# A change to a kernel

A Trainium2 kernel in Tile. Each change is traced through the code before it is run; then its result is given, and at the end why.

## The inputs

From the reference program:

~~~python
D_MODEL = 1024
BATCH = 1
SEQ = 512
DEPTH = 1
MOBA_HEADS = 8
MOBA_HEAD_DIM = 64
MOBA_BLOCK = 256
MOBA_TOPK = 3
MOBA_Q_CHUNK = 16
MOBA_WIDTH = MOBA_HEADS * MOBA_HEAD_DIM
DIFF_HEADS = 4
DIFF_HEAD_DIM = 64
DIFF_Q_BLOCK = 128
DIFF_WIDTH = DIFF_HEADS * 2 * DIFF_HEAD_DIM
N_BRANCHES = 2
IN_COLS = 3 * MOBA_WIDTH + 3 * DIFF_WIDTH + N_BRANCHES * D_MODEL
D_FF = -(-8 * D_MODEL // (3 * 256)) * 256
NORM_EPS = 1e-6
SUBLN_EPS = 1e-5
ALIBI_MAX_BIAS = 8.0
NEG = -1e30
CHUNK = 64
N_MEM = 256
MEM_HEADS = 4
MEM_HEAD_DIM = D_MODEL // MEM_HEADS
MIX_WIDTH = D_MODEL
HG_WIDTH = MIX_WIDTH // 2
HG_HEADS = 4
HG_HEAD_DIM = HG_WIDTH // HG_HEADS
SB_WIDTH = MIX_WIDTH - HG_WIDTH
SB_HEADS = 8
SB_HEAD_DIM = SB_WIDTH // SB_HEADS
SB_BLOCK = 128
D_FF_2 = 2816
IN_COLS_2 = 4 * HG_WIDTH + 3 * SB_WIDTH
EPS = 1e-6
_drawn_inputs = setup_inputs
def setup_inputs(seed=0):
    out = dict(first_inputs(seed))
    for name, value in second_inputs(seed + 1).items():
        if name != "x":
            out[name + "_2"] = value
    return out
def setup_inputs(seed=0):
    import zlib
    import numpy as np
    out = dict(_drawn_inputs(seed))
    spreads = {}
    factors = {'lam_q1': 8.0,
     'ffn1_norm_2': 8.0,
     'mix_norm_2': 4.5,
     'hg_gnorm_2': 8.0,
     'sb_gnorm_2': 46.897,
     'mem_q_norm_2': 8.0,
     'mem_kv_norm_2': 8.0,
     'ffn2_norm_2': 25.719}
    for name, (base, spread) in spreads.items():
        noise = np.random.default_rng([zlib.crc32(name.encode()), seed]).standard_normal(out[name].shape)
        drawn = base * np.exp(spread * noise) if base else spread * noise
        out[name] = __import__('jax').numpy.asarray(drawn.astype(out[name].dtype))
    for name, factor in factors.items():
        out[name] = (out[name] * factor).astype(out[name].dtype)
    return out
~~~

## The kernel

This version passes the check below. Parts that the changes do not touch are left out, as marked.

~~~python
# ... lines 1 to 4 stand in the diff
from concourse import mybir
from concourse.masks import make_identity
from concourse._compat import with_exitstack
F32 = mybir.dt.float32
F32R = mybir.dt.float32r
U8 = mybir.dt.uint8
AF = mybir.ActivationFunctionType
ALU = mybir.AluOpType
AX = mybir.AxisListType
P = 128
S = 512
D = 1024
KT = D // P
DFF = 2816
NF = DFF // P
BIG = 1.0e30
LN2 = math.log(2.0)
ALIBI = [2.0 ** (-8.0 * (i + 1) / 12.0) for i in range(12)]
DIFF_SLOPES = [ALIBI[i] for i in (2, 5, 8, 11)]
MOBA_SLOPES = [ALIBI[i] for i in (0, 1, 3, 4, 6, 7, 9, 10)]
# ... lines 25 to 30 stand in the diff
    ctx: ExitStack,
    tc: tile.TileContext,
    x,
    norm_mix_pre_g,
    w_in,
    w_branch_a,
    w_branch_b,
    lam_q1,
    lam_k1,
    lam_q2,
# ... lines 41 to 58 left out
    w_out_2,
# ... lines 60 to 69 left out
):
    nc = tc.nc
    V, A, G, T = nc.vector, nc.scalar, nc.gpsimd, nc.tensor
    cp = ctx.enter_context(tc.tile_pool(name="cp", bufs=1))
    sp = ctx.enter_context(tc.tile_pool(name="sp", bufs=1))
# ... lines 75 to 78 left out
    def nm(s):
        uid[0] += 1
        return f"{s}_{uid[0]}"
    def big(tag, bufs, dt=F32, cols=512):
        return sp.tile([P, cols], dt, tag=tag, bufs=bufs, name=nm(tag))
    def qt(dt=F32R):
        return big("q", 16, dt)
    def st(dt=F32R):
        return big("s", 16, dt)
    def yt(dt=F32):
        return big("y", 8, dt)
    def wt(dt=F32):
        return big("w", 20, dt)
    def acc():
        return pa.tile([P, 512], F32, tag="a", name=nm("a"))
    def aux():
        return pb.tile([P, 512], F32, tag="b", name=nm("b"))
    def col(n=4, bufs=32):
        return sp.tile([P, n], F32, tag=f"c{n}", bufs=bufs, name=nm("c"))
    def f32(t):
        return t.bitcast(F32)
    ident = cp.tile([P, P], F32, name="ident")
    make_identity(nc, ident)
    ones_c = cp.tile([P, 1], F32, name="ones_c")
# ... lines 103 to 106 left out
    def x_rows(src):
        res = {}
# ... lines 109 to 123 left out
    def gcol(name, k):
        if name == "mix_pre":
            return gain0[:, k:k + 1]
        c = offs[name] + k
        return gains[:, c:c + 1]
# ... lines 129 to 159 left out
        V.tensor_reduce(lams, lamp, axis=AX.X, op=ALU.add)
# ... lines 161 to 166 left out
    def wslab(src, kt, cols):
        res = []
        per = max(1, 1024 // cols)
        k = 0
        while k < kt:
            n = min(per, kt - k)
            raw = sp.tile([P, 1024], F32, tag="wr", bufs=3, name=nm("wr"))
            hi = sp.tile([P, 1024], F32R, tag="wh", bufs=3, name=nm("wh"))
            lo = sp.tile([P, 1024], F32R, tag="wl", bufs=3, name=nm("wl"))
            u = n * cols
            with tc.high_priority(WPRIO):
                nc.sync.dma_start(
                    raw[:, :u].rearrange("p (k c) -> p k c", c=cols),
                    src[k * P:(k + n) * P, :].rearrange("(k p) c -> p k c", p=P),
                )
                A.copy(hi[:, :u], raw[:, :u])
                V.tensor_tensor(lo[:, :u], raw[:, :u], f32(hi[:, :u]), op=ALU.subtract)
            res.append((k, n, hi[:, :u].rearrange("p (k c) -> p k c", c=cols),
                        lo[:, :u].rearrange("p (k c) -> p k c", c=cols)))
            k += n
        return res
    def mm3(ps, lh, ll, rh, rl, first, last):
        T.matmul(ps, lh, rh, start=first, stop=False)
        T.matmul(ps, lh, rl, start=False, stop=False)
        T.matmul(ps, ll, rh, start=False, stop=last)
    def slab_feat(slab, kt, act, bank=None):
        for m in range(2):
            ps = (bank or acc)()
            for (k, n, hi, lo) in slab:
                for j in range(n):
                    ah, al = act[k + j]
                    sl = slice(m * P, (m + 1) * P)
                    mm3(ps[:, :ah.shape[-1]], hi[:, j, sl], lo[:, j, sl], ah, al, k + j == 0, k + j == kt - 1)
            yield ps
    def slab_tok(slab, kt, act, ntt, cols):
        for t in range(ntt):
            if t % 2 == 0:
                bank = acc()
            ps = bank[:, (t % 2) * 256:(t % 2) * 256 + cols]
            sl = slice(t * P, (t + 1) * P)
            for (k, n, hi, lo) in slab:
                for j in range(n):
                    ah, al = act[k + j]
                    mm3(ps, ah[:, sl], al[:, sl], hi[:, j, :], lo[:, j, :], k + j == 0, k + j == kt - 1)
            yield ps
    def split(hi, lo, src, scale=None):
        if scale is None:
            A.copy(hi, src)
            V.tensor_tensor(lo, src, f32(hi), op=ALU.subtract)
        else:
            A.activation(hi, src, AF.Copy, scale=scale)
            V.scalar_tensor_tensor(lo, src, scale, f32(hi), op0=ALU.mult, op1=ALU.subtract)
    def token_sums(s_tile):
        ps = aux()
# ... lines 221 to 224 left out
        ps = aux()
# ... lines 226 to 232 left out
        V.tensor_scalar(a, sums[0], sums[1], eps, op0=ALU.add, op1=ALU.add)
# ... lines 234 to 239 left out
    class PreNorm:
# ... lines 241 to 243 left out
        def row(self, t, parts, sums=None, outs=None):
            r = rms_col(sums or [squares(p_) for p_ in parts], 1e-6)
            for u in range(2):
                o = yt() if outs is None else outs[u]
                if u == 0:
                    A.activation(o, parts[u], AF.Copy, scale=r)
                else:
                    V.tensor_scalar(o, parts[u], r, None, op0=ALU.mult)
                self.s[t, u] = o
        def operand(self):
            res = []
            for k in range(KT):
                ps = aux()
                for t in range(4):
                    T.transpose(ps[:, t * P:(t + 1) * P],
                                self.s[t, k // 4][:, (k % 4) * P:(k % 4 + 1) * P], ident)
                hh = big("h", 16, F32R)
                hl = big("h", 16, F32R)
                split(hh, hl, ps, gcol(self.g, k))
                res.append((hh, hl))
            return res
    class PostNorm:
        def __init__(self, gain, xs, outs, pre):
            self.x, self.outs, self.pre = xs, outs, pre
            self.gb = []
            for u in range(2):
                g = wt()
                nc.sync.dma_start(g, gain[:, u * 512:(u + 1) * 512].to_broadcast([P, 512]))
                self.gb.append(g)
            self.f = {}
        def add(self, t, c0, f):
            self.f.setdefault(t, []).append((c0, f, squares(f)))
        def row(self, t):
            r = rms_col([su for _, _, su in self.f[t]], 1e-6)
            sums = []
            for c0, f, _ in self.f[t]:
# ... lines 280 to 282 left out
                V.scalar_tensor_tensor(y, f, r, self.gb[u][:, o:o + w], op0=ALU.mult, op1=ALU.mult)
                V.tensor_tensor(xp, xp, y, op=ALU.add)
                sums.append(squares(xp))
            self.pre.row(t, [self.x[t, u] for u in range(2)], sums, [self.outs[t, u] for u in range(2)])
    x_d = dp.tile([S, D], F32, name="x_d")
# ... lines 288 to 294 left out
    dist = cp.tile([P, 640], F32, tag="k0", name="dist")
    G.iota(dist, pattern=[[-1, 640]], base=384, channel_multiplier=1,
           allow_small_or_imprecise_dtypes=True)
    distm = cp.tile([P, 512], F32, tag="k1", name="distm")
    G.affine_select(distm, dist[:, :512], pattern=[[-1, 512]], base=384, channel_multiplier=1,
                    compare_op=ALU.is_ge, fill=1000.0 * BIG)
    own = cp.tile([P, 384], F32, name="own")
    G.memset(own, -LN2)
    G.affine_select(own, own, pattern=[[-1, 384]], base=128, channel_multiplier=1,
                    compare_op=ALU.is_ge, fill=BIG)
    W1 = w_in[0]
    def halves_of(ps, scale=None, tag="q"):
        hi, lo = big(tag, 16, F32R), big(tag, 16, F32R)
        split(hi, lo, ps, scale)
        return hi, lo
    def proj(W, c0):
        return slab_feat(wslab(W[:, c0:c0 + 256], KT, 256), KT, h)
# ... lines 312 to 333 stand in the diff
            if g % 2 == 0:
                hi, lo = big(tag, 16, F32R), big(tag, 16, F32R)
            sl = slice((g % 2) * 256, (g % 2) * 256 + 256)
            split(hi[:, sl], lo[:, sl], ps)
            for m in range(2):
                o = (g % 2) * 256 + m * P
                res[m].append((hi[:, o:o + P], lo[:, o:o + P]))
        return res
    def qk3(ps, q, k, hs, qs, ks):
        mm3(ps, q[0][hs, qs], q[1][hs, qs], k[0][hs, ks], k[1][hs, ks], True, True)
    def softmax_rows(pt, bias, ps, su):
        mn = col(1)
        V.tensor_tensor_reduce(out=pt, in0=bias, in1=ps, scale=1.0, scalar=3.0e38,
                               op0=ALU.add, op1=ALU.min, accum_out=mn)
        A.activation(pt, pt, AF.Exp, bias=mn, scale=-1.0, accum_out=su)
    def softmax_pv(ptiles, nks, accum):
        for pair in range(2):
            i0 = 2 * pair
            nj = max(nks[i0], nks[i0 + 1]) // P
            banks, cur, used = [], [], 0
            for j in range(nj):
                us = [u for u in range(2) if nks[i0 + u] > j * P]
                if used + len(us) > 4:
                    banks.append(cur)
                    cur, used = [], 0
                cur.append((j, us, used))
                used += len(us)
            banks.append(cur)
            for bank in banks:
                ps = aux()
                tot = 0
                for (j, us, o) in bank:
                    for n, u in enumerate(us):
                        T.transpose(ps[:, (o + n) * P:(o + n + 1) * P],
                                    ptiles[i0 + u][:, j * P:(j + 1) * P], ident)
                        tot = max(tot, (o + n + 1) * P)
                hi, lo = wt(F32R), wt(F32R)
                split(hi[:, :tot], lo[:, :tot], ps[:, :tot])
# ... lines 372 to 375 left out
    def moba_proj(half, tag):
        c0 = half * 256
        qs = [halves_of(ps, -0.125, tag) for ps in proj(W1, c0)]
        ks, ksums = [], []
        for ps in proj(W1, 512 + c0):
            ks.append(halves_of(ps, None, tag))
            ksum = col(1)
            V.tensor_reduce(ksum, ps[:, :256], axis=AX.X, op=ALU.add)
            ksums.append(ksum)
        return qs, ks, ksums, values_padded(W1, 1024 + c0, tag)
    def moba_pair(half, m, qs, ks, ksums, vs):
        qm, km, ksum = qs[m], ks[m], ksums[m]
        vm = [v[m] for v in vs]
        kmean = col(2, 8)
        V.memset(kmean, 0.0)
        V.tensor_scalar(kmean[0:64, 0:1], ksum[0:64], 1.0 / 256, None, op0=ALU.mult)
        V.tensor_scalar(kmean[64:128, 1:2], ksum[64:128], 1.0 / 256, None, op0=ALU.mult)
        gp = aux()
        for i in range(2):
            for b in range(2):
                T.matmul(gp[:, 2 * i:2 * i + 2], f32(qm[b])[:, (2 + i) * P:(3 + i) * P], kmean,
# ... lines 397 to 400 left out
        V.tensor_scalar(e0, ge, BIG, None, op0=ALU.mult)
        V.tensor_scalar(s1, ge, -1.0, -BIG, op0=ALU.add, op1=ALU.mult)
        V.tensor_scalar(s2, ge, -1.0, -LN2, op0=ALU.add, op1=ALU.mult)
        sums = col(8)
        pvp = aux()
        first = [True]
        for hh in range(2):
            hs = slice(hh * 64, hh * 64 + 64)
# ... lines 409 to 414 left out
            for i in range(4):
# ... lines 416 to 419 left out
                if i < 2:
                    bias = dsm[:, P - i * P:P - i * P + nk]
                else:
                    u = 384 - i * P
                    c = (i - 2) * 2 + hh
                    bias = wt()
# ... lines 426 to 441 left out
        rb = aux()
# ... lines 443 to 445 left out
        V.tensor_tensor(y, y, rb, op=ALU.mult)
        ya.append(y)
    def diff_proj(half, tag):
        c0 = half * 256
        return ([halves_of(ps, -0.125, tag) for ps in proj(W1, 1536 + c0)],
                [halves_of(ps, None, tag) for ps in proj(W1, 2048 + c0)], values(W1, 2560 + c0, tag))
    def diff_head(half, m, qs, ks, vs):
        sums = col(4)
        qm, km, vm = qs[m], ks[m], vs[m]
# ... lines 455 to 458 left out
        for i in range(4):
            nk = nks[i]
            prob = []
            for b in range(2):
                hs = slice(b * 64, b * 64 + 64)
# ... lines 464 to 477 left out
        def accum(j, q0, n, hi, lo, m=m):
# ... lines 479 to 481 left out
        sq, o = wt(), wt()
# ... lines 483 to 486 left out
        V.tensor_tensor(a, sums, sums, op=ALU.mult)
# ... lines 488 to 490 left out
        V.tensor_tensor(r, r, sums, op=ALU.mult)
        rb = bcast(r)
        y = yt()
        V.scalar_tensor_tensor(y, o, sgain, rb, op0=ALU.mult, op1=ALU.mult)
        yb.append(y)
    for half in range(2):
        ops = moba_proj(half, "qs"[half])
# ... lines 498 to 502 left out
    for half in range(2):
        ops = diff_proj(half, "qs"[half])
# ... lines 505 to 529 left out
    WKV = mem_w_kv_2[0]
# ... lines 531 to 550 left out
        for hd in heads:
# ... lines 552 to 555 left out
    def mem_values(heads):
        for hd in heads:
            slab = wslab(WKV[:, D + hd * 256:D + (hd + 1) * 256], KT, 256)
# ... lines 559 to 562 left out
    def wide(src, kt, act, emit, parts):
        for c0, cols, by_token in parts:
            slab = wslab(src[:, c0:c0 + cols], kt, cols)
            accs = [aux()[:, :cols] for t in range(4)]
            def piece(t, k, n, hi, lo):
                sl = slice(t * P, (t + 1) * P)
                for j in range(n):
                    ah, al = act[k + j]
                    mm3(accs[t], ah[:, sl], al[:, sl], hi[:, j, :], lo[:, j, :], k + j == 0, k + j == kt - 1)
            if by_token:
                for t in range(4):
                    for p_ in slab:
                        piece(t, *p_)
                    emit(t, c0, accs[t])
            else:
                for p_ in slab:
                    for t in range(4):
                        piece(t, *p_)
                for t in range(4):
                    emit(t, c0, accs[t])
# ... lines 583 to 587 left out
    def emit_o(t, c0, ps):
        if c0 + ps.shape[-1] < D:
            f = fts[t, c0 // 512][:, c0 % 512:c0 % 512 + ps.shape[-1]]
            A.copy(f, ps)
            pn.add(t, c0, f)
        else:
            pn.add(t, c0, ps)
            pn.row(t)
    WIDE_K = ((0, 512, False), (512, 256, True), (768, 256, True))
    wide(w_out[0], KT, merged, emit_o, WIDE_K)
    mem_keys((0, 1, 2))
    h = pre.operand()
    def ffn(wg, wu, wd, emit):
        for gi, (a, b) in enumerate(FGROUPS):
            mids = []
            for j in range(a, b, 2):
                gates = []
                for ps in slab_feat(wslab(wg[:, j * P:j * P + 256], KT, 256), KT, h):
                    t = wt()
                    A.activation(t, ps, AF.Silu)
                    gates.append(t)
                for t, ps in zip(gates, slab_feat(wslab(wu[:, j * P:j * P + 256], KT, 256), KT, h, aux)):
                    V.tensor_tensor(t, ps, t, op=ALU.mult)
                    hi, lo = qt(), st()
                    split(hi, lo, t)
                    mids.append((hi, lo))
            n = b - a
            wide(wd[a * P:b * P], n, mids, lambda t, c0, ps, gi=gi: emit(gi, t, c0 // 512, ps),
# ... lines 616 to 619 left out
    def emit1(gi, t, u, ps):
        f = fts[t, u]
        if gi == 0:
            A.copy(f, ps)
        else:
            V.tensor_tensor(f, f, ps, op=ALU.add)
        if gi == len(FGROUPS) - 1:
            pn.add(t, 512 * u, f)
# ... lines 628 to 633 left out
    pre = PreNorm("mix2")
    sums = {}
    def emit2(gi, t, u, ps):
        xp = xt[t, u]
        V.scalar_tensor_tensor(xp, ps, 0.5, xp, op0=ALU.mult, op1=ALU.add)
        if gi == len(FGROUPS) - 1:
            spill(t, u, xp)
            sums[t, u] = squares(xp)
            if u == 1:
                pre.row(t, [xt[t, 0], xt[t, 1]], [sums[t, 0], sums[t, 1]])
# ... lines 644 to 649 stand in the diff
    V.tensor_tensor(lbe0, lbr[:, 0:4], lbm, op=ALU.subtract)
    V.tensor_tensor(lbe1, lbr[:, 4:8], lbm, op=ALU.subtract)
    lb = cp.tile([P, 4], F32, name="lb")
    lbc = cp.tile([P, 4], F32, name="lbc")
    reset = cp.tile([P, 512], F32, tag="k0", name="reset")
    G.memset(reset, 1.0)
    G.memset(reset.rearrange("p (c t) -> p c t", t=64)[:, :, 0:1], 0.0)
    masks = {}
    mall = cp.tile([P, 2048], U8, tag="k1", name="mall")
    mtmp = wt()[:, :256]
    for hl in (64,) + LEVELS:
        nb = 64 // hl
        G.memset(mtmp, 1.0)
        G.affine_select(mtmp, mtmp, pattern=[[0, 4], [-2 * hl, nb], [0, hl]], base=0,
                        channel_multiplier=1, compare_op=ALU.is_ge, fill=0.0)
        G.affine_select(mtmp, mtmp, pattern=[[0, 4], [2 * hl, nb], [0, hl]], base=hl - 1,
                        channel_multiplier=-1, compare_op=ALU.is_ge, fill=0.0)
        mk = mall[:, len(masks) * 256:(len(masks) + 1) * 256]
        G.tensor_copy(mk, mtmp)
        masks[hl] = mk
    ctmp = wt()[:, :P]
    tri = cp.tile([P, P], F32R, name="tri")
    G.memset(ctmp, -1.0)
    G.affine_select(ctmp, ctmp, pattern=[[-1, P]], base=0, channel_multiplier=1,
                    compare_op=ALU.is_ge, fill=0.0)
    V.tensor_copy(tri, ctmp)
    mones = cp.tile([P, P], F32R, name="mones")
    G.memset(ctmp, -1.0)
    V.tensor_copy(mones, ctmp)
    identr = cp.tile([P, P], F32R, name="identr")
    V.tensor_copy(identr, ident)
    strict = wt()[:, :P]
    G.memset(strict, 1.0)
    G.affine_select(strict, strict, pattern=[[1, P]], base=0, channel_multiplier=-1,
                    compare_op=ALU.is_gt, fill=0.0)
    negm = cp.tile([P, P], F32R, name="negm")
    V.tensor_scalar(negm, strict, -1.0, BIG, op0=ALU.add, op1=ALU.mult)
    ones_hg = cp.tile([P, P], F32, name="ones_hg")
    V.memset(ones_hg, 1.0 / 128)
    ones_sb = cp.tile([P, P], F32, name="ones_sb")
    V.memset(ones_sb, 0.0)
    V.memset(ones_sb[0:64, 0:64], 1.0 / 64)
    V.memset(ones_sb[64:128, 64:128], 1.0 / 64)
    small = cp.tile([P, 2], F32, name="small")
    V.memset(small[:, 0:1], 1e-30)
    V.memset(small[:, 1:2], 1e-6)
    tiny, eps6 = small[:, 0:1], small[:, 1:2]
    def rstd_rows(sq, ones):
        ps = aux()
        T.matmul(ps, ones, sq, start=True, stop=True)
        A.activation(sq, ps, AF.Ln, bias=eps6)
# ... lines 701 to 733 stand in the diff
        b = f
# ... lines 735 to 748 stand in the diff
        def decayed(e, hl):
            el, eu = halves(e, hl)
            if hl == 64:
                A.activation(el, el, AF.Exp)
                A.activation(eu, halves(b, hl)[1], AF.Exp)
            else:
# ... lines 755 to 761 stand in the diff
            nb = 256 // hl
            ref = bl[:, :, hl - 1:hl].to_broadcast([P, nb, hl])
            G.tensor_tensor(el, ref, bl, op=ALU.subtract)
# ... lines 765 to 770 stand in the diff
                T.matmul(ps[:, gg * 64:(gg + 1) * 64], e[:, gg * P:(gg + 1) * P], up,
                         start=True, stop=True)
            V.copy_predicated(
# ... lines 774 to 779 stand in the diff
            nb = 256 // hl
            lowc, upc = col(8), col(8)
            tv = tot.rearrange("p (b u c) -> p b u c", u=2, c=nch)
            lv = lowc[:, :4].rearrange("p (b c) -> p b c", c=nch)
            uv = upc[:, :4].rearrange("p (b c) -> p b c", c=nch)
            G.tensor_copy(lv[:, :, nch - 1], tv[:, :, 0, nch - 1])
            G.memset(uv[:, :, 0:1], 0.0)
            for c in range(nch - 1):
                G.tensor_tensor(lv[:, :, nch - 2 - c], lv[:, :, nch - 1 - c],
                                tv[:, :, 0, nch - 2 - c], op=ALU.add)
                G.tensor_tensor(uv[:, :, c + 1], uv[:, :, c], tv[:, :, 1, c], op=ALU.add)
            e = wt()
            ev = e.rearrange("p (b u c t) -> p b u c t", u=2, c=nch, t=64)
            bv = b.rearrange("p (b u c t) -> p b u c t", u=2, c=nch, t=64)
            for bb in range(nb):
                V.tensor_tensor(ev[:, bb, 0], lv[:, bb].unsqueeze(2).to_broadcast([P, nch, 64]),
                                bv[:, bb, 0], op=ALU.subtract)
                V.tensor_tensor(ev[:, bb, 1], uv[:, bb].unsqueeze(2).to_broadcast([P, nch, 64]),
                                bv[:, bb, 1], op=ALU.add)
            decayed(e, hl)
            ps = aux()
            if hl == 128:
                for bb in range(2):
                    T.matmul(ps[:, bb * P:(bb + 1) * P], e[:, bb * 256:bb * 256 + P],
                             e[:, bb * 256 + P:bb * 256 + 256], start=True, stop=True)
                w = 256
            else:
                for bb in range(2):
                    T.matmul(ps[:, bb * 256:(bb + 1) * 256], e[:, bb * P:(bb + 1) * P],
                             e[:, 256:512], start=True, stop=True)
                w = 512
            if hl == 128:
                hi = wt(F32R)
                hi, lo = hi[:, :256], hi[:, 256:]
            else:
# ... lines 815 to 823 stand in the diff
            hi, lo = offd[128]
            work.append((2 * bb, bb * 256 + P, P, hi[:, bb * P:(bb + 1) * P], lo[:, bb * P:(bb + 1) * P]))
        for bb in range(2):
            hi, lo = offd[256]
            work.append((bb, 256, 256, hi[:, bb * 256:(bb + 1) * 256], lo[:, bb * 256:(bb + 1) * 256]))
        for n, (j, t0, w, hi, lo) in enumerate(work):
            mm3(po[:, t0:t0 + w], vm[j][0], vm[j][1], hi, lo,
                n == 0, n == len(work) - 1)
# ... lines 832 to 908 stand in the diff
        A.activation(lb, lbe0, AF.Exp)
        A.activation(lbc, lbe1, AF.Exp)
        lbs = col()
        V.tensor_tensor(lbs, lb, lbc, op=ALU.add)
# ... lines 913 to 935 stand in the diff
    def residual(gname):
        pre = PreNorm(gname)
        sums = {}
        def emit(t, c0, ps):
            u, o, w = c0 // 512, c0 % 512, ps.shape[-1]
            xp = xt[t, u][:, o:o + w]
            V.tensor_tensor(xp, xp, ps, op=ALU.add)
            sums.setdefault(t, []).append(squares(xp))
            if c0 + w == D:
# ... lines 945 to 947 left out
    wide(w_out_2[0][NP1 * P:], KT - NP1, msp[NP1:], emit, ((0, 512, False), (512, 512, True)))
    h = pre.operand()
    mo = []
    for hd in range(4):
        qts = [halves_of(ps, 0.0625, "s") for ps in proj(mem_w_q_2[0], hd * 256)]
        kraw = sp.tile([P, 1024], F32, tag="wr", bufs=3, name=nm("wr"))
        khi = sp.tile([P, 1024], F32R, tag="wh", bufs=3, name=nm("wh"))
        klo = sp.tile([P, 1024], F32R, tag="wl", bufs=3, name=nm("wl"))
        nc.sync.dma_start(kraw, kv_d[hd])
        split(khi, klo, kraw)
        pts = []
        for i in range(4):
            ps = aux()
            for m in range(2):
                qs_ = slice(i * P, (i + 1) * P)
                ks_ = slice(m * 256, (m + 1) * 256)
                mm3(ps[:, :256], qts[m][0][:, qs_], qts[m][1][:, qs_], khi[:, ks_], klo[:, ks_], m == 0, m == 1)
            ng, su, rs = col(1), col(1), col(1)
            V.tensor_reduce(ng, ps[:, :256], axis=AX.X, op=ALU.max, negate=True)
            if i % 2 == 0:
                pt2 = wt()
            pt = pt2[:, (i % 2) * 256:(i % 2) * 256 + 256]
            A.activation(pt, ps[:, :256], AF.Exp, bias=ng, accum_out=su)
            V.reciprocal(rs, su)
            V.tensor_scalar(pt, pt, rs, None, op0=ALU.mult)
            pts.append(pt)
        pth = []
        for j in range(2):
            ps = aux()
            for i in range(4):
                T.transpose(ps[:, i * P:(i + 1) * P], pts[i][:, j * P:(j + 1) * P], ident)
            hi, lo = wt(F32R), wt(F32R)
            split(hi, lo, ps)
            pth.append((hi, lo))
        for dt in range(2):
            po = aux()
            for j in range(2):
                vs = slice(512 + j * 256 + dt * P, 512 + j * 256 + (dt + 1) * P)
                mm3(po, khi[:, vs], klo[:, vs], pth[j][0], pth[j][1], j == 0, j == 1)
            mo.append(halves_of(po, None, "q"))
    pre, emit = residual("ffn2")
    wide(mem_w_o_2[0], KT, mo, emit, WIDE_K)
    h = pre.operand()
    fg = []
    for u in range(2):
        g = wt()
        nc.scalar.dma_start(g, final_norm_2[u * 512:(u + 1) * 512].unsqueeze(0).to_broadcast([P, 512]))
        fg.append(g)
    fsum = {}
    def emit3(gi, t, u, ps):
        xp = xt[t, u]
        V.scalar_tensor_tensor(xp, ps, 0.5, xp, op0=ALU.mult, op1=ALU.add)
# ... lines 1000 to 1005 left out
        for w in range(2):
            o = wt()
            V.scalar_tensor_tensor(o, xt[t, w], r, fg[w], op0=ALU.mult, op1=ALU.mult)
# ... lines 1009 to 1018 left out
def kernel(**inputs):
# ... lines 1020 to 1024 left out
    for name in _INS:
        a = _np.ascontiguousarray(inputs[name])
        arrays[f"in_{name}_dram"] = a
        args.append(nc.dram_tensor(f"in_{name}_dram", a.shape, mybir.dt.from_np(a.dtype),
                                   kind="ExternalInput").ap())
    for i, (shape, dtype) in enumerate(_OUTS):
        args.append(nc.dram_tensor(f"out_{i}_dram", shape, mybir.dt.from_np(_np.dtype(dtype)),
# ... lines 1032 to 1036 left out
~~~

## The check

Each version is built for the chip and then run in the instruction-level simulator with its race detector on. The run must end, and the outputs must be finite and agree with the reference within bounds. A version can fail by a data race, a semaphore race, a deadlock, NaN or inf, wrong values, a read of memory that it has not written, or a refusal by the build. The simulator fills memory that was never written with NaN and refuses most reads of bytes that still belong to an earlier tile. Tile gives a tile its slot at its first write; tiles of one tag take their slots in the order in which the code first writes them, while other ready work may be reordered; a deadlock over slots is found when the kernel is built.

## Change 1, to the kernel above

~~~diff
--- before.py
+++ after.py
@@ -1,4 +1,5 @@
 import math
+from collections import namedtuple
 from contextlib import ExitStack
 import concourse.bass as bass
 import concourse.tile as tile
@@ -25,6 +26,10 @@
 LAM_INIT = 0.2
 LEVELS = (32, 16, 8, 4, 2, 1)
 WPRIO = 3000
+WIDTH = 5
+Step = namedtuple("Step", "pe dve act lat free need")
+def STEP(pe=0.0, dve=0.0, act=0.0, lat=0.0, free=0, need=0):
+    return Step(pe, dve, act, lat, free, need)
 FGROUPS = ((0, 8), (8, 16), (16, 22))
 @with_exitstack
 def transformer_blocks_kernel(
@@ -312,22 +317,21 @@
     def proj_tok(W, c0):
         for g, ps in enumerate(slab_tok(wslab(W[:, c0:c0 + 256], KT, 256), KT, h, 4, 256)):
             yield g, ps
+    def padded(ps, tag):
+        hi, lo = big(tag, 16, F32R), big(tag, 16, F32R)
+        data = []
+        for u in (hi, lo):
+            G.memset(f32(u).rearrange("p (m c) -> p m c", m=2)[:, :, 64:192], 0.0)
+            data.append([u[:, hh * 192:hh * 192 + 320].rearrange("p (m c) -> p m c", c=64)[:, 0:5:4]
+                         for hh in range(2)])
+        src = ps.rearrange("p (m hh c) -> p m hh c", m=2, hh=2)
+        for hh in range(2):
+            A.copy(data[0][hh], src[:, :, hh])
+            V.tensor_tensor(data[1][hh], src[:, :, hh], f32(data[0][hh]), op=ALU.subtract)
+        return [[[u[:, m * 256 + hh * P:m * 256 + (hh + 1) * P] for u in (hi, lo)]
+                 for hh in range(2)] for m in range(2)]
     def values_padded(W, c0, tag):
-        res = []
-        for g, ps in proj_tok(W, c0):
-            hi, lo = big(tag, 16, F32R), big(tag, 16, F32R)
-            data = []
-            for u in (hi, lo):
-                G.memset(f32(u).rearrange("p (m c) -> p m c", m=2)[:, :, 64:192], 0.0)
-                data.append([u[:, hh * 192:hh * 192 + 320].rearrange("p (m c) -> p m c", c=64)[:, 0:5:4]
-                             for hh in range(2)])
-            src = ps.rearrange("p (m hh c) -> p m hh c", m=2, hh=2)
-            for hh in range(2):
-                A.copy(data[0][hh], src[:, :, hh])
-                V.tensor_tensor(data[1][hh], src[:, :, hh], f32(data[0][hh]), op=ALU.subtract)
-            res.append([[[u[:, m * 256 + hh * P:m * 256 + (hh + 1) * P] for u in (hi, lo)]
-                         for hh in range(2)] for m in range(2)])
-        return res
+        return [padded(ps, tag) for _, ps in proj_tok(W, c0)]
     def values(W, c0, tag):
         res = [[], []]
         for g, ps in proj_tok(W, c0):
@@ -644,6 +648,7 @@
     ffn(ffn1_w_gu_2[0][:, :DFF], ffn1_w_gu_2[0][:, DFF:], ffn1_w_down_2[0], emit2)
     mem_values((2, 3))
     h = pre.operand()
+    NP1 = 6
     lbr = gains[:, offs["lb"]:offs["lb"] + 8]
     lbm, lbe0, lbe1 = col(), col(), col()
     V.tensor_tensor(lbm, lbr[:, 0:4], lbr[:, 4:8], op=ALU.max)
@@ -701,33 +706,16 @@
         A.activation(sq, sq, AF.Exp, scale=-0.5)
         return sq
     W2 = w_in_2[0]
-    mixed = [None] * 8
+    store = {}
+    msp = [None] * 8
+    part = {}
     def sigmoid(dst, src):
         A.activation(dst, src, AF.Exp, scale=-1.0)
         A.activation(dst, dst, AF.Copy, bias=1.0)
         V.reciprocal(dst, dst)
-    def hgrn_proj(half, tag):
-        c0 = half * 256
-        fs, qs, gs = [], [], []
-        for m, ps in enumerate(proj(W2, 512 + c0)):
-            hd = half * 2 + m
-            f = big(tag, 16)
-            sigmoid(f, ps)
-            V.tensor_scalar(f, f, lbc[:, hd:hd + 1], lb[:, hd:hd + 1], op0=ALU.mult, op1=ALU.add)
-            fs.append(f)
-        for ps in proj(W2, c0):
-            q = big(tag, 16)
-            A.copy(q, ps)
-            qs.append(q)
-        for ps in proj(W2, 1536 + c0):
-            g = big(tag, 16)
-            sigmoid(g, ps)
-            V.tensor_tensor(g, g, ps, op=ALU.mult)
-            gs.append(g)
-        return fs, qs, gs, values(W2, 1024 + c0, tag)
-    def hgrn_head(half, m, fs, qs, gs, vs):
-        hd = half * 2 + m
-        q, f, g = qs[m], fs[m], gs[m]
+    def hgrn_chain(hd):
+        q, f, g, vm = store["q", hd], store["f", hd], store["g", hd], store["v", hd]
+        yield STEP(need=1)
         kf = wt()
         A.activation(kf, f, AF.Copy, scale=-1.0, bias=1.0)
         A.activation(f, f, AF.Ln, bias=tiny)
@@ -735,14 +723,6 @@
         V.tensor_tensor_scan(out=b, data0=reset, data1=f, initial=0.0, op0=ALU.mult, op1=ALU.add)
         bc = b.rearrange("p (c t) -> p c t", t=64)
         tot = bc[:, :, 63]
-        ad = wt()
-        ps = aux()
-        for gg in range(4):
-            sl = slice(gg * P, (gg + 1) * P)
-            T.matmul(ps[:, sl], kf[:, sl], q[:, sl], start=True, stop=True)
-        V.tensor_tensor(ad.rearrange("p (g t) -> p g t", g=4),
-                        ps.rearrange("p (g t) -> p g t", g=4),
-                        ident.unsqueeze(1).to_broadcast([P, 4, P]), op=ALU.mult)
         def halves(t, hl):
             v = t.rearrange("p (b u c) -> p b u c", u=2, c=hl)
             return v[:, :, 0, :], v[:, :, 1, :]
@@ -755,7 +735,7 @@
                 A.activation(e, e, AF.Exp)
             V.tensor_tensor(el, el, halves(kf, hl)[0], op=ALU.mult)
             V.tensor_tensor(eu, eu, halves(q, hl)[1], op=ALU.mult)
-        for hl in (64,) + LEVELS:
+        def exponents(hl):
             e = wt()
             el, eu = halves(e, hl)
             bl, bu = halves(b, hl)
@@ -765,6 +745,22 @@
             if hl != 64:
                 G.tensor_tensor(eu, bu, ref, op=ALU.subtract)
             decayed(e, hl)
+            return e
+        order = (64,) + LEVELS
+        es = [exponents(hl) for hl in order[:2]]
+        ad = wt()
+        ps = aux()
+        for gg in range(4):
+            sl = slice(gg * P, (gg + 1) * P)
+            T.matmul(ps[:, sl], kf[:, sl], q[:, sl], start=True, stop=True)
+        V.tensor_tensor(ad.rearrange("p (g t) -> p g t", g=4),
+                        ps.rearrange("p (g t) -> p g t", g=4),
+                        ident.unsqueeze(1).to_broadcast([P, 4, P]), op=ALU.mult)
+        yield STEP(pe=0.43, dve=2.6, act=2.4, lat=4.0, need=1, free=1)
+        for n, hl in enumerate(order):
+            if n + 2 < len(order):
+                es.append(exponents(order[n + 2]))
+            e = es[n]
             ps = aux()
             for gg in range(4):
                 up = e[:, gg * P:(gg + 1) * P].rearrange("p (b u c) -> p b u c", u=2, c=hl)[:, :, 1, :]
@@ -774,6 +770,7 @@
                 halves(ad, hl)[1],
                 masks[hl].rearrange("p (b c) -> p b c", c=hl),
                 ps[:, :256].rearrange("p (b c) -> p b c", c=hl))
+            yield STEP(pe=0.21, dve=1.1, act=0.5, lat=1.0, need=1, free=1)
         offd = {}
         for hl in (128, 256):
             nch = hl // 64
@@ -815,9 +812,9 @@
                 hi, lo = wt(F32R), wt(F32R)
             split(hi, lo, ps[:, :w])
             offd[hl] = (hi, lo)
+            yield STEP(pe=0.3, dve=2.0, act=0.9, lat=1.0, need=1, free=1)
         adh, adl = wt(F32R), wt(F32R)
         split(adh, adl, ad)
-        vm = vs[m]
         po = aux()
         work = [(j, j * P, P, adh[:, j * P:(j + 1) * P], adl[:, j * P:(j + 1) * P]) for j in range(4)]
         for bb in range(2):
@@ -832,77 +829,140 @@
         sq, o = wt(), wt()
         A.activation(sq, po, AF.Square)
         A.copy(o, po)
+        yield STEP(pe=1.6, act=1.0, lat=1.0, need=1, free=1)
         rb = rstd_rows(sq, ones_hg)
         V.scalar_tensor_tensor(o, o, gcol("hg_g", hd), rb, op0=ALU.mult, op1=ALU.mult)
         y = yt()
         V.tensor_tensor(y, o, g, op=ALU.mult)
-        mixed[hd] = y
-    SB_PIECES = (((1, 0), (3, 384)), ((2, 0),), ((0, 0),))
-    def sb_proj(half, tag):
-        c0 = half * 256
-        return ([halves_of(ps, 0.125, tag) for ps in proj(W2, 2048 + c0)],
-                [halves_of(ps, None, tag) for ps in proj(W2, 2560 + c0)], values_padded(W2, 3072 + c0, tag))
-    def pair_tile(n):
-        if n <= 256:
-            t = wt(F32R)
-            return t[:, :256], t[:, 256:]
-        return wt(F32R), wt(F32R)
-    def sb_pair(half, m, qs, ks, vs):
-        qm, km = qs[m], ks[m]
-        vm = [v[m] for v in vs]
-        po = aux()
-        for hh in range(2):
-            hs = slice(hh * 64, hh * 64 + 64)
-            sps, held = {}, []
-            for pi, piece in enumerate(SB_PIECES):
-                ps = aux()
-                n = sum(S - j * P for j, _ in piece)
-                for q_, (j, o) in enumerate(piece):
-                    w = S - j * P
-                    z = ps[:, o:o + w]
-                    js, ts = slice(j * P, (j + 1) * P), slice(j * P, S)
-                    T.matmul(z, km[0][hs, js], qm[0][hs, ts], start=q_ == 0, stop=False, skip_group_check=True)
-                    T.matmul(z, km[0][hs, js], qm[1][hs, ts], start=False, stop=False, skip_group_check=True)
-                    T.matmul(z, km[1][hs, js], qm[0][hs, ts], start=False, stop=False, skip_group_check=True)
-                    T.matmul(z[:, :P], identr, negm, start=False, stop=False, skip_group_check=True)
-                z = ps[:, :n]
-                t = wt()
-                A.activation(t[:, :n], z, AF.Abs)
-                A.activation(t[:, :n], t[:, :n], AF.Exp, scale=-1.0)
-                A.activation(t[:, :n], t[:, :n], AF.Ln, bias=1.0)
-                V.scalar_tensor_tensor(t[:, :n], z, 0.0, t[:, :n], op0=ALU.max, op1=ALU.add)
-                hi, lo = pair_tile(n)
-                V.tensor_copy(hi[:, :n], t[:, :n])
-                V.tensor_tensor(lo[:, :n], t[:, :n], f32(hi[:, :n]), op=ALU.subtract)
-                for j, o in piece:
-                    sps[j] = [part[:, o:o + S - j * P] for part in (hi, lo)]
-                held.append((ps, t, n))
-            for pi in (2, 0, 1):
-                piece = SB_PIECES[pi]
-                ps, t, n = held[pi]
-                for q_, (j, o) in enumerate(piece):
-                    w = S - j * P
-                    jobs = [(tri, sps[j][b], 0) for b in range(2)]
-                    for j2 in range(j + 1, 4):
-                        jobs += [(mones, sps[j2][b], (j2 - j) * P) for b in range(2)]
-                    for x_, (lh, part, o2) in enumerate(jobs):
-                        T.matmul(ps[:, o + o2:o + w], lh, part, start=False,
-                                 stop=q_ == len(piece) - 1 and x_ == len(jobs) - 1, skip_group_check=True)
-                A.activation(t[:, :n], ps[:, :n], AF.Exp)
-                wh, wl = pair_tile(n)
-                split(wh[:, :n], wl[:, :n], t[:, :n])
-                for j, o in piece:
-                    w = S - j * P
-                    mm3(po[:, j * P:], vm[j][hh][0], vm[j][hh][1], wh[:, o:o + w], wl[:, o:o + w],
-                        hh == 0 and j == 0, hh == 1 and pi == 1)
+        msp[hd] = halves_of(y, None, "q")
+        yield STEP(pe=0.85, dve=1.8, act=1.5, lat=4.0, free=1)
+    SB_PIECES = (((3, 0), (2, 128)), ((1, 0),), ((0, 0),))
+    def sb_piece(pair, hh, pi):
+        qm, km, vm = store["sq", pair], store["sk", pair], store["sv", pair]
+        st_ = store.setdefault(("sb", pair), {"count": 0, "sp": {}})
+        owner = "owner" not in st_
+        st_["owner"] = True
+        yield STEP(need=2 if owner else 1)
+        if owner:
+            st_["po"] = aux()
+        sps = st_["sp"]
+        piece = SB_PIECES[pi]
+        hs = slice(hh * 64, hh * 64 + 64)
+        ps = aux()
+        n = sum(S - j * P for j, _ in piece)
+        for q_, (j, o) in enumerate(piece):
+            z = ps[:, o:o + S - j * P]
+            js, ts = slice(j * P, (j + 1) * P), slice(j * P, S)
+            T.matmul(z, km[0][hs, js], qm[0][hs, ts], start=q_ == 0, stop=False, skip_group_check=True)
+            T.matmul(z, km[0][hs, js], qm[1][hs, ts], start=False, stop=False, skip_group_check=True)
+            T.matmul(z, km[1][hs, js], qm[0][hs, ts], start=False, stop=False, skip_group_check=True)
+            T.matmul(z[:, :P], identr, negm, start=False, stop=False, skip_group_check=True)
+        z = ps[:, :n]
+        t = wt()
+        A.activation(t[:, :n], z, AF.Abs)
+        A.activation(t[:, :n], t[:, :n], AF.Exp, scale=-1.0)
+        A.activation(t[:, :n], t[:, :n], AF.Ln, bias=1.0)
+        V.scalar_tensor_tensor(t[:, :n], z, 0.0, t[:, :n], op0=ALU.max, op1=ALU.add)
+        hi, lo = wt(F32R), wt(F32R)
+        V.tensor_copy(hi[:, :n], t[:, :n])
+        V.tensor_tensor(lo[:, :n], t[:, :n], f32(hi[:, :n]), op=ALU.subtract)
+        for j, o in piece:
+            sps[hh, j] = [part_[:, o:o + S - j * P] for part_ in (hi, lo)]
+        yield STEP(pe=n / 800 + 0.06, dve=n / 320 + 0.2, act=n / 460 + 0.4, lat=3.5)
+        for q_, (j, o) in enumerate(piece):
+            w = S - j * P
+            jobs = [(tri, sps[hh, j][b], 0) for b in range(2)]
+            for j2 in range(j + 1, 4):
+                jobs += [(mones, sps[hh, j2][b], (j2 - j) * P) for b in range(2)]
+            for x_, (lh, part_, o2) in enumerate(jobs):
+                T.matmul(ps[:, o + o2:o + w], lh, part_, start=False,
+                         stop=q_ == len(piece) - 1 and x_ == len(jobs) - 1, skip_group_check=True)
+        A.activation(t[:, :n], ps[:, :n], AF.Exp)
+        wh, wl = wt(F32R), wt(F32R)
+        split(wh[:, :n], wl[:, :n], t[:, :n])
+        yield STEP(pe=(0.43, 0.64, 1.07)[pi], dve=n / 960 + 0.1, act=n / 700 + 0.2, lat=2.0, free=1)
+        po = st_["po"]
+        for j, o in piece:
+            w = S - j * P
+            mm3(po[:, j * P:], vm[j][hh][0], vm[j][hh][1], wh[:, o:o + w], wl[:, o:o + w],
+                st_["count"] == 0, st_["count"] == 7)
+            st_["count"] += 1
+        yield STEP(pe=n / 800)
+    def sb_tail(pair):
+        yield STEP(need=1)
+        po = store["sb", pair]["po"]
         sq, o = wt(), wt()
         A.activation(sq, po, AF.Square)
         A.copy(o, po)
+        yield STEP(act=1.0, lat=1.2, free=1)
         rb = rstd_rows(sq, ones_sb)
-        ti = half * 2 + m
         y = yt()
-        V.scalar_tensor_tensor(y, o, gcol("sb_g", ti), rb, op0=ALU.mult, op1=ALU.mult)
-        mixed[4 + ti] = y
+        V.scalar_tensor_tensor(y, o, gcol("sb_g", pair), rb, op0=ALU.mult, op1=ALU.mult)
+        msp[4 + pair] = halves_of(y, None, "q")
+        yield STEP(pe=0.85, dve=1.2, act=1.5, lat=3.0, free=1)
+    def fill_feat(W, c0, consume, dve, act):
+        slab = wslab(W[:, c0:c0 + 256], KT, 256)
+        for m in range(2):
+            ps = acc()
+            sl = slice(m * P, (m + 1) * P)
+            for (k, n, hi, lo) in slab:
+                for j in range(n):
+                    ah, al = h[k + j]
+                    mm3(ps, hi[:, j, sl], lo[:, j, sl], ah, al, k + j == 0, k + j == KT - 1)
+                yield STEP(pe=2.56, dve=0.6, act=0.5)
+            consume(m, ps)
+            yield STEP(dve=dve, act=act)
+    def fill_tok(W, c0, kt, ops, consume, dve, act):
+        for g, ps in enumerate(slab_tok(wslab(W[:, c0:c0 + 256], kt, 256), kt, ops, 4, 256)):
+            yield STEP(pe=0.32 * kt, dve=0.6, act=0.5)
+            consume(g, ps)
+            yield STEP(dve=dve, act=act)
+    def weave(chains, fills, width, banks):
+        now = dve = act = 0.0
+        done = {}
+        active, todo, queue, cur = [], list(chains), list(fills), None
+        def take(gen):
+            nonlocal now, dve, act, banks
+            st_ = next(gen)
+            now += st_.pe
+            dve = max(dve, now) + st_.dve
+            act = max(act, now) + st_.act
+            banks += st_.free
+            return st_
+        while active or todo or queue or cur:
+            for c in list(todo):
+                if len(active) >= width:
+                    break
+                name, req, fn = c
+                if all(r in done for r in req):
+                    todo.remove(c)
+                    gen = fn()
+                    active.append([name, gen, max([done[r] for r in req] + [0.0]), next(gen).need])
+            can = [c for c in active if c[3] <= banks]
+            due = [c for c in can if c[2] <= now]
+            if not due:
+                if cur is None and queue and all(r in done for r in queue[0][1]):
+                    name, _, fn = queue.pop(0)
+                    cur = name, fn()
+                if cur is not None:
+                    try:
+                        take(cur[1])
+                    except StopIteration:
+                        done[cur[0]] = max(now, dve, act) + 0.5
+                        cur = None
+                    continue
+                due = [min(can, key=lambda c: c[2])]
+                now = max(now, due[0][2])
+            c = due[0]
+            banks -= c[3]
+            c[3] = 0
+            try:
+                st_ = take(c[1])
+                c[2] = max(now + st_.lat, dve if st_.dve else 0.0, act if st_.act else 0.0)
+                c[3] = st_.need
+            except StopIteration:
+                done[c[0]] = c[2]
+                active.remove(c)
     load = A.preload_act_table_set("natural_log_exp_and_others")
     tc.keep_in_program_order(load)
     with tc.issue_after(load.ins):
@@ -913,23 +973,86 @@
         V.reciprocal(lbs, lbs)
         V.tensor_tensor(lb, lb, lbs, op=ALU.mult)
         V.tensor_scalar(lbc, lb, -1.0, 1.0, op0=ALU.mult, op1=ALU.add)
+        def take_f(half):
+            def consume(m, ps):
+                hd = half * 2 + m
+                f = qt(F32)
+                sigmoid(f, ps)
+                V.tensor_scalar(f, f, lbc[:, hd:hd + 1], lb[:, hd:hd + 1], op0=ALU.mult, op1=ALU.add)
+                store["f", hd] = f
+            return consume
+        def take_q(half):
+            def consume(m, ps):
+                q = qt(F32)
+                A.copy(q, ps)
+                store["q", half * 2 + m] = q
+            return consume
+        def take_g(half):
+            def consume(m, ps):
+                g = qt(F32)
+                sigmoid(g, ps)
+                V.tensor_tensor(g, g, ps, op=ALU.mult)
+                store["g", half * 2 + m] = g
+            return consume
+        def take_v(half):
+            def consume(g, ps):
+                if g % 2 == 0:
+                    store["vt", half] = qt(), qt()
+                hi, lo = store["vt", half]
+                sl = slice((g % 2) * 256, (g % 2) * 256 + 256)
+                split(hi[:, sl], lo[:, sl], ps)
+                for m in range(2):
+                    o = (g % 2) * 256 + m * P
+                    store.setdefault(("v", half * 2 + m), []).append((hi[:, o:o + P], lo[:, o:o + P]))
+            return consume
+        def take_s(half, key, scale):
+            def consume(m, ps):
+                store[key, half * 2 + m] = halves_of(ps, scale, "s")
+            return consume
+        def take_sv(half):
+            def consume(g, ps):
+                v = padded(ps, "s")
+                for m in range(2):
+                    store.setdefault(("sv", half * 2 + m), []).append(v[m])
+            return consume
+        def take_p(c0):
+            def consume(t, ps):
+                u, o = c0 // 512, c0 % 512
+                if o == 0:
+                    part[t, u] = big("h", 16)
+                A.copy(part[t, u][:, o:o + 256], ps)
+            return consume
+        fills, chains = [], []
         for half in range(2):
-            ops = hgrn_proj(half, "q")
-            for m in range(2):
-                hgrn_head(half, m, *ops)
-            ops = sb_proj(half, "s")
-            for m in range(2):
-                sb_pair(half, m, *ops)
-    NP1 = 6
-    msp = []
-    part = {}
-    def emit_p(t, c0, ps):
-        part[t, c0 // 512] = big("h", 16)
-        A.copy(part[t, c0 // 512], ps)
-    for k, y in enumerate(mixed):
-        msp.append(halves_of(y, None, "q"))
-        if k == NP1 - 1:
-            wide(w_out_2[0][:NP1 * P], NP1, msp, emit_p, ((0, 512, False), (512, 512, False)))
+            c0 = half * 256
+            old = [("hg", hd) for hd in range(2 * half)]
+            for key, col0, mk, d_, a_ in (("f", 512, take_f, 1.3, 1.0), ("q", 0, take_q, 0.0, 0.5),
+                                          ("g", 1536, take_g, 1.3, 1.0)):
+                fills.append(((key, half), old, lambda col0=col0, mk=mk, half=half, d_=d_, a_=a_:
+                              fill_feat(W2, col0 + half * 256, mk(half), d_, a_)))
+            fills.append((("v", half), old, lambda half=half:
+                          fill_tok(W2, 1024 + half * 256, KT, h, take_v(half), 0.4, 0.3)))
+            for hd in (2 * half, 2 * half + 1):
+                chains.append((("hg", hd), [(k_, half) for k_ in "fqgv"], lambda hd=hd: hgrn_chain(hd)))
+            old = [("sb", pr) for pr in range(2 * half)]
+            for key, col0, scale in (("sq", 2048, 0.125), ("sk", 2560, None)):
+                fills.append(((key, half), old, lambda col0=col0, key=key, scale=scale, half=half:
+                              fill_feat(W2, col0 + half * 256, take_s(half, key, scale), 0.6, 0.6)))
+            fills.append((("sv", half), old, lambda half=half:
+                          fill_tok(W2, 3072 + half * 256, KT, h, take_sv(half), 0.4, 0.3)))
+            for pr in (2 * half, 2 * half + 1):
+                keys = []
+                for hh in range(2):
+                    for pi in range(3):
+                        keys.append((pr, hh, pi))
+                        chains.append(((pr, hh, pi), [(k_, half) for k_ in ("sq", "sk", "sv")],
+                                       lambda pr=pr, hh=hh, pi=pi: sb_piece(pr, hh, pi)))
+                chains.append((("sb", pr), keys, lambda pr=pr: sb_tail(pr)))
+        for c0 in range(0, D, 256):
+            fills.append((("part", c0), [("hg", hd) for hd in range(4)] + [("sb", 0), ("sb", 1)], lambda c0=c0:
+                          fill_tok(w_out_2[0][:NP1 * P], c0, NP1, msp, take_p(c0), 0.0, 0.3)))
+        with tc.manual_schedule(engines={mybir.EngineType.PE}):
+            weave(chains, fills, WIDTH, 6)
     xt = x_rows(x_d)
     for key, xp in xt.items():
         G.tensor_tensor(xp, xp, part[key], op=ALU.add)
~~~

### Trace

1. Hunks in order.
 - Header: `WIDTH`, `Step` and `STEP`, which are Python bookkeeping only.
 - `padded`: body lifted out of `values_padded`, two tiles per group under the given tag.
 - `NP1 = 6` moved up.
 - `mixed` replaced by `store`, `msp`, `part`; `hgrn_proj` removed.
 - `hgrn_head` becomes the generator `hgrn_chain`, with exponents computed two levels ahead (tag w) and one aux bank per step.
 - The head's end now writes `msp[hd] = halves_of(y, None, "q")`.
 - `sb_pair` is cut into `sb_piece` and `sb_tail`; `SB_PIECES` regrouped; the tail writes two "q" tiles.
 - `fill_feat`, `fill_tok`, `weave`: emission order driven by a time model.
 - Consumers: f, q, g, v in tag q; sq, sk, sv in tag s; part in tag h.
 - `emit_p` and its `wide` removed; PE placed in manual order.

2. `padded`: for hh=0 the view is columns 0:320 in blocks of 64, taking blocks 0 and 4, so 0:64 and 256:320. For hh=1 it is columns 192:512, so 192:256 and 448:512. The memset covers 64:192 and 320:448. All 512 columns are written before the slices m*256+hh*128 are read, the same code as before.

3. SB pieces. Piece 0 holds j=3 at 0:128 and j=2 at 128:384, n=384. Piece 1 is j=1, n=384. Piece 2 is j=0, n=512. Each fits one 512-column bank. The j=3 matmul starts the bank and j=2 writes clear columns with start=False, which overwrites. In the second phase, j=2 uses `tri` at 128:384 and `mones` with sp[3] at 256:384, widths 256 and 128. These agree.

4. Do the accumulations into `po` still start correctly now that j=3 can come first? `st_["count"] == 0` sets start on columns 384:512 only. A later j=2 covers 256:512 with start=False. The Trainium skill's PSUM page says first_mm clears the bits over the whole bank and each element then overwrites or adds by its own bit. Columns 256:384 overwrite and 384:512 add. Four j values times two hh give counts 0 to 7, and `count == 7` is the stop. The values hold.

5. Bank reservation. An ordinary piece takes 1 and frees 1. The owner takes 2 and frees 1, and the tail takes 1 and frees `po` and then the `rb` bank. Each hgrn step takes one aux tile and frees one. The books balance at 6. The aux pool's own count is in left-out lines. Can piece 1 run its second phase before piece 0's first, since the owner needs 2? That would need exactly one free bank while piece 0 waits; chains of that moment hold few, and piece 0 stands before piece 1 in `active`. Not shown to happen.

6. Tag h: `part` creates 8 tiles while `h` fills 16 slots. `queue.pop(0)` is FIFO and the part fills are last, so every reader of `h` is emitted earlier and the slots come free. Closed.

7. Tag s: half 0 takes sq 4, sk 4 and sv 4 groups × 2 = 8, total 16 of 16. Half 1's fills require `("sb", 0)` and `("sb", 1)`, after which all 16 have had their last reader. Closed.

8. Tag q, 16 slots. Half 0: `f = qt(F32)` twice, `q` twice, `g` twice, and `store["vt", half] = qt(), qt()` at g=0 and g=2, which is 4. That makes 10. When hg 0 and hg 1 finish, these 10 are dead, and `msp[0]`, `msp[1]` hold 4. Both tails `sb_tail(0)` and `sb_tail(1)` add `msp[4]`, `msp[5]`, another 4. Who reads these 8 last? Only the `("part", c0)` fills, which require `("hg", hd) for hd in range(4)`. So they stay live until hg 2 and hg 3 are done.

9. Half 1 needs 10 more from the same tag: f 2, q 2, g 2, v 4. Chains hg 2 and hg 3 require all four fills, so none of those 10 can be released while v1 is still being written. With all 8 msp tiles live, f1, q1, g1 bring the count to 14, v1's g=0 pair to 16, and v1's g=2 pair asks for slots 17 and 18.

10. Does the weave really emit both sb tails that early? FIFO order puts sq0, sk0, sv0 before f1, so the pieces can start no later than f1, width permitting. The four half-1 fills cost about 4 × 10.2 = 41 of `now`, and due chains are taken first. Twelve pieces cost about 22 of pe in all, in about three rounds of width 5, each piece carrying latencies 3.5 and 2. With dve near 25 and act near 26, plus the tails, the second tail lands near 35 to 45. The fills, which get only the remaining time, finish v1 near 41+24 = 65. So the tails precede v1's end.

11. If instead a tail came just after v1 was emitted, live would be msp 0 and 1 (4) plus 10, which is 14. The first tail reaches 16 and the second asks for 18, unless a half-1 head has already released tiles. A head releases f (as `b`) and q only after its off-diagonal steps, some 16 or more units later. That order is far from the modelled one.

12. Can other ready work rescue it? v1's g=2 `A.copy` into the new hi tile waits for a q slot. Every occupied slot is either an msp tile, read by the part fills, or an f/q/g/v tile of half 1, read by hg 2 and 3. The heads need v1's g=2 data, and the part fills need the heads' `msp[2]`, `msp[3]`. PE order is manual as well. The cycle is closed. The old code kept heads in `mixed`, as yt tiles (8 slots for 8 outputs), and took q slots for msp only after all heads were done.

13. Tag w: a head holds kf, ad and up to three e tiles. A piece holds t, hi, lo with sps kept until its pi=2. Five chains come near 20, a further possible squeeze, though not needed for the finding.

14. The arithmetic and PSUM rewrites look sound. The q tag is asked for 18 live tiles against 16, with each release lying behind the blocked write. The forecast is a slot deadlock, found at the build.

Verdict before the run: it deadlocks (chance of passing: 10 in 100).

### Result

The version deadlocked.

~~~text
DeadlockException: Deadlock detected!
Tile wh_2098_11394 (needed by I-11397, InstTensorCopy from kernel.py::187) is waiting for a slot of tag 'wh' of pool 'sp' (bufs=3); all of that tag's slots are held by wh_2083_11266, wh_2086_11272, wh_2095_11388.
Tile wr_2147_11687 (needed by I-11690, InstDMACopy from kernel.py::183) is waiting for a slot of tag 'wr' of pool 'sp' (bufs=3); all of that tag's slots are held by wr_2097_11393, wr_2122_11539, wr_2125_11545.
Tile q_2092_11357 (needed by I-11359, InstTensorCopy from kernel.py::219) is waiting for a slot of tag 'q' of pool 'sp' (bufs=16); all of that tag's slots are held by q_1949_10582, q_1950_10583, q_1987_10749, q_1988_10750, q_2045_11012, q_2046_11013, q_2053_11066, q_2059_11118, q_2060_11119, q_2061_11122, q_2069_11164, q_2071_11191, q_2079_11230, q_2081_11260, q_2089_11302, q_2090_11303.
If the tiles on a line above must be live at the same time, raise bufs= for their tag or give some of them another tag.
  line 1156, in kernel: with tile.TileContext(nc) as tc:
~~~

## Trying a fix

Steps 8, 9 and 12 found it. The message's third line shows `q_2092_11357` waiting at 16 of 16 slots: eight held by finished `msp` halves, eight by half 1's f, q, g and first v pair. Its `wh` and `wr` waits are weight slabs likely queued behind that stall. Finished outputs need storage outside q until the heads end.

~~~diff
--- before.py
+++ after.py
@@ -835,5 +835,5 @@
         y = yt()
         V.tensor_tensor(y, o, g, op=ALU.mult)
-        msp[hd] = halves_of(y, None, "q")
+        msp[hd] = y
         yield STEP(pe=0.85, dve=1.8, act=1.5, lat=4.0, free=1)
     SB_PIECES = (((3, 0), (2, 128)), ((1, 0),), ((0, 0),))
@@ -899,5 +899,5 @@
         y = yt()
         V.scalar_tensor_tensor(y, o, gcol("sb_g", pair), rb, op0=ALU.mult, op1=ALU.mult)
-        msp[4 + pair] = halves_of(y, None, "q")
+        msp[4 + pair] = y
         yield STEP(pe=0.85, dve=1.2, act=1.5, lat=3.0, free=1)
     def fill_feat(W, c0, consume, dve, act):
@@ -918,4 +918,8 @@
             consume(g, ps)
             yield STEP(dve=dve, act=act)
+    def fill_split():
+        for k in range(NP1):
+            msp[k] = halves_of(msp[k], None, "q")
+            yield STEP(dve=0.6, act=0.6)
     def weave(chains, fills, width, banks):
         now = dve = act = 0.0
@@ -1049,4 +1053,5 @@
                                        lambda pr=pr, hh=hh, pi=pi: sb_piece(pr, hh, pi)))
                 chains.append((("sb", pr), keys, lambda pr=pr: sb_tail(pr)))
+        fills.append((("split", 0), [("hg", hd) for hd in range(4)] + [("sb", 0), ("sb", 1)], fill_split))
         for c0 in range(0, D, 256):
             fills.append((("part", c0), [("hg", hd) for hd in range(4)] + [("sb", 0), ("sb", 1)], lambda c0=c0:
@@ -1054,4 +1059,6 @@
         with tc.manual_schedule(engines={mybir.EngineType.PE}):
             weave(chains, fills, WIDTH, 6)
+        for k in range(NP1, 8):
+            msp[k] = halves_of(msp[k], None, "q")
     xt = x_rows(x_d)
     for key, xp in xt.items():
~~~

Each of the eight outputs now waits in its own y slot, as `mixed` did in the passing kernel, so half 1 needs only 10 q slots. Six splits take 12 once all heads have ended, and the last two bring q to 16. The splits release y before `x_rows`. Head and piece order before the splits is unchanged. The remaining risk is a second shortage, in w or the PSUM pools, that the first deadlock hid. Chance of passing: 77 in 100.

The patched version stopped with an error in the simulator.

~~~text
RuntimeError: I-10748: start=False matmul into b_1949_10582 accumulates into some of its elements and overwrites others (their has_written bits differ): an earlier matmul of the group wrote a different footprint
~~~

### A second try, on top of the first

The slot deadlock is gone: the patched version builds and reaches the simulator, where a second fault of the change shows. `I-10748` is a `start=False` matmul into the aux tile `b_1949_10582`, likely `po` of an `sb` pair. The passing kernel took piece 2, j=0, first, so its start wrote all 512 columns and later writes only added. The new `SB_PIECES` puts `(3, 0), (2, 128)` first. With `st_["count"] == 0`, j=3 starts on 384:512; j=2 then writes 256:512, overwriting 256:384 and adding to 384:512. Step 4 describes that mixture, which the simulator refuses. Here each `start=False` matmul into `po` is to meet one state of the bits. Cutting it at the lowest column already written does so for every order of pieces; score banks and `hgrn_chain` never mix states.

~~~diff
--- before.py
+++ after.py
@@ -840,5 +840,5 @@
     def sb_piece(pair, hh, pi):
         qm, km, vm = store["sq", pair], store["sk", pair], store["sv", pair]
-        st_ = store.setdefault(("sb", pair), {"count": 0, "sp": {}})
+        st_ = store.setdefault(("sb", pair), {"count": 0, "low": 4, "sp": {}})
         owner = "owner" not in st_
         st_["owner"] = True
@@ -885,6 +885,11 @@
         for j, o in piece:
             w = S - j * P
-            mm3(po[:, j * P:], vm[j][hh][0], vm[j][hh][1], wh[:, o:o + w], wl[:, o:o + w],
-                st_["count"] == 0, st_["count"] == 7)
+            cut = max(j, st_["low"])
+            for a_, b_ in ((j, cut), (cut, 4)):
+                if a_ < b_:
+                    ws = slice(o + (a_ - j) * P, o + (b_ - j) * P)
+                    mm3(po[:, a_ * P:b_ * P], vm[j][hh][0], vm[j][hh][1], wh[:, ws], wl[:, ws],
+                        st_["count"] == 0, st_["count"] == 7)
+            st_["low"] = min(st_["low"], j)
             st_["count"] += 1
         yield STEP(pe=n / 800)
~~~

At count 0 `low` is 4, so one range starts the bank. A later smaller j gets one range of unwritten columns and one of written columns; any other j gets one written range. At count 7 one j=0 block has already come, so `low` is 0 and one range carries the stop. Starting on some columns and continuing on others is what the passing head already does. Added matmuls leave the modelled order alone; a value error or race further on remains possible. Chance of passing: 85 in 100.

The patched version passed the check.

The passing run confirms both patches together; the patched version was not run on a chip. The first cures the slot cycle and gives up splitting each output as its chain ends. The second quiets the simulator: by the PSUM page's bit rule the uncut matmul gives the same sums, and the cut adds matmuls. The `w` and PSUM-pool risks did not show. That `b_1949_10582` is `po` rests on the printed code, in which no other bank of the new chains meets a mixed state; the second patch changes only the matmuls into `po`, and the error is gone.

## Why change 1 failed

The message gives the rule that decides the build: a tile waits while live tiles hold all slots of its tag. The cycle comes from the code. Before the change, outputs stayed in `mixed` as y tiles and took q slots only after every head had ended.

The second rule comes from the simulator's message: one `start=False` matmul without `skip_group_check` may not add to some of its elements and overwrite others. The old piece order, j=0 first, kept every later matmul inside columns already written.

On a chip. The build stops while the instructions are being ordered, so no program exists and nothing reaches a chip.

The trace in hindsight. The forecast was right for the build. Steps 8, 9 and 12 decided it.

Step 4 described the mixed overwrite and add exactly, and its rule speaks for the chip's values. The check also refuses such a matmul, so steps 4 and 14 left a second failure unforecast; the deadlock hid it until the first try.

Step 10's time "near 35 to 45" was an estimate. The order of the names in the message suggests that the second tail's pair, `q_2059_11118` and `q_2060_11119`, came between half 1's two f tiles, ahead of its q, g and v tiles. Step 11's "16 or more units" was also a guess.

Step 5 rested on left-out lines for the pool's size. Its doubt about a missing `sps` entry is settled, since the weave finished before the build stopped on slots. Its books and step 13's w squeeze caused no failure in the patched version.

To carry over. When serial blocks become interleaved chains and results move into a tag that their producers also use, count the tag's live tiles at the last projection before the results' first reader. Then check whether that reader depends on the projection waiting for a slot. When the blocks of one accumulation are reordered, check also that each matmul without a start and without `skip_group_check` meets one state of the written bits: the simulator refuses a mixture in it, although the bit rule gives each element a defined value.
